# A change to a kernel

A Trainium2 kernel in Tile. Each change is traced through the code before it is run; then its result is given, and at the end why.

## The reference

~~~python
import jax, jax.numpy as jnp
from jax import lax
import numpy as np
D_MODEL = 1024
BATCH = 1
SEQ = 1024
DEPTH = 2
N_HEADS = 8
N_KV_HEADS = 2
HEAD_DIM = 64
ATTN_WIDTH = N_HEADS * HEAD_DIM
KV_WIDTH = N_KV_HEADS * HEAD_DIM
WINDOW = 128
ROT_DIM = HEAD_DIM // 4
ROPE_THETA = 500000.0
HGRN_HEADS = 4
HGRN_HEAD_DIM = 128
HGRN_WIDTH = HGRN_HEADS * HGRN_HEAD_DIM
CHUNK = 64
NORM_EPS = 1e-6
MASK_VALUE = -1e30
SPLITS = (ATTN_WIDTH, KV_WIDTH, KV_WIDTH, ATTN_WIDTH,
          HGRN_WIDTH, HGRN_WIDTH, HGRN_WIDTH, HGRN_WIDTH,
          D_MODEL, D_MODEL)
IN_WIDTH = 2 * ATTN_WIDTH + 2 * KV_WIDTH + 4 * HGRN_WIDTH + 2 * D_MODEL
kernel_name = 'hybrid_swa_sink_hgrn2_gated_merge'
def rms_norm(x, w):
    xf = x.astype(jnp.float32)
    y = xf * lax.rsqrt(jnp.mean(xf * xf, axis=-1, keepdims=True) + NORM_EPS)
    return (y * w.astype(jnp.float32)).astype(x.dtype)
def partial_rope(x, positions):
    half = ROT_DIM // 2
    inv_freq = jnp.power(ROPE_THETA, -jnp.arange(half, dtype=jnp.float32) * (2.0 / ROT_DIM))
    ang = positions.astype(jnp.float32)[..., None] * inv_freq
    cos = jnp.cos(ang)[:, :, None, :]
    sin = jnp.sin(ang)[:, :, None, :]
    xr = x[..., :ROT_DIM].astype(jnp.float32)
    x1, x2 = xr[..., :half], xr[..., half:]
    rot = jnp.concatenate([x1 * cos - x2 * sin, x2 * cos + x1 * sin], axis=-1)
    return jnp.concatenate([rot.astype(x.dtype), x[..., ROT_DIM:]], axis=-1)
def sliding_window_attention(q, k, v, sinks):
    B, T = q.shape[0], q.shape[1]
    nb = T // WINDOW
    G = N_HEADS // N_KV_HEADS
    qb = q.astype(jnp.float32).reshape(B, nb, WINDOW, N_KV_HEADS, G, HEAD_DIM) * (HEAD_DIM ** -0.5)
    def band(a):
        a = a.astype(jnp.float32).reshape(B, nb, WINDOW, N_KV_HEADS, HEAD_DIM)
        prev = jnp.pad(a[:, :-1], ((0, 0), (1, 0), (0, 0), (0, 0), (0, 0)))
        return jnp.concatenate([prev, a], axis=2)
    kb, vb = band(k), band(v)
    blk = jnp.arange(nb)[:, None]
    qpos = blk * WINDOW + jnp.arange(WINDOW)[None, :]
    kpos = (blk - 1) * WINDOW + jnp.arange(2 * WINDOW)[None, :]
    delta = qpos[:, :, None] - kpos[:, None, :]
    mask = (delta >= 0) & (delta < WINDOW) & (kpos[:, None, :] >= 0)
    s = jnp.einsum('bnqhgd,bnkhd->bhgnqk', qb, kb)
    s = jnp.where(mask, s, MASK_VALUE)
    sink = sinks.astype(jnp.float32).reshape(N_KV_HEADS, G)[None, :, :, None, None, None]
    m = jnp.maximum(jnp.max(s, axis=-1, keepdims=True), sink)
    p = jnp.exp(s - m)
    p = p / (jnp.sum(p, axis=-1, keepdims=True) + jnp.exp(sink - m))
    o = jnp.einsum('bhgnqk,bnkhd->bnqhgd', p, vb)
    return o.reshape(B, T, ATTN_WIDTH)
def hgrn2_recurrence(q, k, v, logf):
    B, T, H, Dk = q.shape
    Dv = v.shape[-1]
    n = T // CHUNK
    def chunks(a):
        return a.reshape(B, n, CHUNK, H, a.shape[-1]).transpose(1, 0, 3, 2, 4)
    causal = jnp.tril(jnp.ones((CHUNK, CHUNK), dtype=bool))[:, :, None]
    def step(S, blk):
        qc, kc, vc, gc = blk
        G = jnp.cumsum(gc, axis=-2)
        diff = G[:, :, :, None, :] - G[:, :, None, :, :]
        decay = jnp.exp(jnp.where(causal, diff, MASK_VALUE))
        scores = jnp.einsum('bhtd,bhsd,bhtsd->bhts', qc, kc, decay)
        o = (jnp.einsum('bhts,bhsv->bhtv', scores, vc)
             + jnp.einsum('bhtd,bhdv->bhtv', qc * jnp.exp(G), S))
        G_end = G[:, :, -1:, :]
        S = (S * jnp.exp(G_end)[:, :, 0, :, None]
             + jnp.einsum('bhsd,bhsv->bhdv', kc * jnp.exp(G_end - G), vc))
        return S, o
    S0 = jnp.zeros((B, H, Dk, Dv), jnp.float32)
    _, o = lax.scan(step, S0, (chunks(q), chunks(k), chunks(v), chunks(logf)))
    return o.transpose(1, 0, 3, 2, 4).reshape(B, T, H, Dv)
def setup_inputs(seed: int = 0) -> dict:
    key = jax.random.key(seed)
    ks = jax.random.split(key, 12)
    f32 = jnp.float32
    x = jax.random.normal(ks[0], (BATCH, SEQ, D_MODEL), f32)
    offsets = jax.random.randint(ks[1], (BATCH, 1), 0, 1024, dtype=jnp.int32)
    positions = (jnp.arange(SEQ, dtype=jnp.int32)[None, :] + offsets).astype(jnp.int32)
    norm_w = 1.0 + 0.02 * jax.random.normal(ks[2], (DEPTH, D_MODEL), f32)
    w_in = jax.random.normal(ks[3], (DEPTH, D_MODEL, IN_WIDTH), f32) * D_MODEL ** -0.5
    attn_sinks = 0.5 * jax.random.normal(ks[4], (DEPTH, N_HEADS), f32)
    hgrn_norm_w = 1.0 + 0.02 * jax.random.normal(ks[5], (DEPTH, HGRN_HEAD_DIM), f32)
    w_up_attn = jax.random.normal(ks[6], (DEPTH, ATTN_WIDTH, D_MODEL), f32) * ATTN_WIDTH ** -0.5
    w_up_hgrn = jax.random.normal(ks[7], (DEPTH, HGRN_WIDTH, D_MODEL), f32) * HGRN_WIDTH ** -0.5
    w_out = jax.random.normal(ks[8], (DEPTH, D_MODEL, D_MODEL), f32) * D_MODEL ** -0.5
    lb_logits = 0.1 * jax.random.normal(ks[9], (DEPTH, HGRN_WIDTH), f32)
    final_norm_w = 1.0 + 0.02 * jax.random.normal(ks[10], (D_MODEL,), f32)
    return {'x': x, 'positions': positions, 'norm_w': norm_w, 'w_in': w_in,
            'attn_sinks': attn_sinks, 'hgrn_norm_w': hgrn_norm_w, 'w_up_attn': w_up_attn,
            'w_up_hgrn': w_up_hgrn, 'w_out': w_out, 'lb_logits': lb_logits,
            'final_norm_w': final_norm_w}
def reference(x, positions, norm_w, w_in, attn_sinks, hgrn_norm_w, w_up_attn, w_up_hgrn,
              w_out, lb_logits, final_norm_w):
    B, T, _ = x.shape
    split_points = [int(s) for s in np.cumsum(SPLITS)[:-1]]
    lb_soft = jax.nn.softmax(lb_logits.astype(jnp.float32), axis=0)
    lb_all = jnp.cumsum(lb_soft, axis=0) - lb_soft[0]
    for layer in range(DEPTH):
        h = rms_norm(x, norm_w[layer])
        proj = h @ w_in[layer]
        (q, k, v, z_attn, q_h, f_h, i_h, g_h, gate_attn, gate_hgrn) = jnp.split(proj, split_points, axis=-1)
        q = partial_rope(q.reshape(B, T, N_HEADS, HEAD_DIM), positions)
        k = partial_rope(k.reshape(B, T, N_KV_HEADS, HEAD_DIM), positions)
        v = v.reshape(B, T, N_KV_HEADS, HEAD_DIM)
        a = sliding_window_attention(q, k, v, attn_sinks[layer]).astype(x.dtype) * jax.nn.silu(z_attn)
        lb = lb_all[layer]
        fx = f_h.astype(jnp.float32)
        logf = jnp.log(lb + (1.0 - lb) * jax.nn.sigmoid(fx))
        kin = (1.0 - lb) * jax.nn.sigmoid(-fx)
        qin = jax.nn.silu(q_h.astype(jnp.float32))
        heads = lambda t: t.reshape(B, T, HGRN_HEADS, HGRN_HEAD_DIM)
        o = hgrn2_recurrence(heads(qin), heads(kin), heads(i_h.astype(jnp.float32)), heads(logf))
        o = o * lax.rsqrt(jnp.mean(o * o, axis=-1, keepdims=True) + NORM_EPS) * hgrn_norm_w[layer].astype(jnp.float32)
        b = o.reshape(B, T, HGRN_WIDTH).astype(x.dtype) * jax.nn.silu(g_h)
        merged = (jax.nn.sigmoid(gate_attn) * (a @ w_up_attn[layer])
                  + jax.nn.sigmoid(gate_hgrn) * (b @ w_up_hgrn[layer]))
        x = x + merged @ w_out[layer]
    return rms_norm(x, final_norm_w)
_drawn_inputs = setup_inputs
def setup_inputs(seed=0):
    import zlib
    import numpy as np
    out = dict(_drawn_inputs(seed))
    spreads = {}
    factors = {'norm_w': 4.126,
     'attn_sinks': 27.08,
     'hgrn_norm_w': 6.191,
     'lb_logits': 8.0,
     'final_norm_w': 8.545}
    for name, (base, spread) in spreads.items():
        noise = np.random.default_rng([zlib.crc32(name.encode()), seed]).standard_normal(out[name].shape)
        drawn = base * np.exp(spread * noise) if base else spread * noise
        out[name] = __import__('jax').numpy.asarray(drawn.astype(out[name].dtype))
    for name, factor in factors.items():
        out[name] = (out[name] * factor).astype(out[name].dtype)
    return out
~~~

## The kernel

This version passes the check below.

~~~python
import math
from contextlib import ExitStack
import numpy as np
import concourse.bass as bass
import concourse.tile as tile
from concourse import mybir
from concourse._compat import with_exitstack
F32 = mybir.dt.float32
F32R = mybir.dt.float32r
I32 = mybir.dt.int32
AF = mybir.ActivationFunctionType
ALU = mybir.AluOpType
AX = mybir.AxisListType
P = 128
T = 1024
D = 1024
DEPTH = 2
NB = T // P
KT = D // P
NH = 8
HD = 64
NHG = 4
EPS = 1e-6
THETA = 500000.0
HALF = 8
IN_W = 5376
OQ, OKV, OZ, OQH, OF, OI, OG, OGA, OGH = 0, 512, 768, 1280, 1792, 2304, 2816, 3328, 4352
NLOW = 5
NSLOT = 38
@with_exitstack
def trunk_kernel(ctx, tc, x, positions, norm_w, w_in, attn_sinks, hgrn_norm_w, w_up_attn,
                 w_up_hgrn, w_out, lb_logits, final_norm_w, c_ident, c_side, c_upper, c_diag, c_lev,
                 c_freq, out):
    nc = tc.nc
    V, S, G, PE = nc.vector, nc.scalar, nc.gpsimd, nc.tensor
    cp = ctx.enter_context(tc.tile_pool(name="cp", bufs=1))
    wp = ctx.enter_context(tc.tile_pool(name="wp", bufs=2))
    sp = ctx.enter_context(tc.tile_pool(name="sp", bufs=NSLOT))
    ap_ = ctx.enter_context(tc.tile_pool(name="ap", bufs=2))
    st = ctx.enter_context(tc.tile_pool(name="st", bufs=3))
    dp = ctx.enter_context(tc.tile_pool(name="dp", bufs=1, space=bass.MemoryType.DRAM))
    pj = ctx.enter_context(tc.tile_pool(name="pj", bufs=3, space=bass.MemoryType.PSUM))
    ps = ctx.enter_context(tc.tile_pool(name="ps", bufs=5, space=bass.MemoryType.PSUM))
    def slot(shape, name, dt=F32):
        return sp.tile(shape, dt, tag="slot", name=name)
    def bank(shape, name):
        return ps.tile(shape, F32, tag="bank", name=name)
    def bcast_row(row, nm):
        t = slot([P, D], nm)
        nc.sync.dma_start(t, row.rearrange("(o d) -> o d", o=1).broadcast_to([P, D]))
        return t
    junk = cp.tile([P, D], F32, name="junk")
    def load_x(b, L):
        xn = slot([P, D], f"x_{L}_{b}")
        nc.sync.dma_start(xn, (x[0] if L == 0 else xd)[b * P:(b + 1) * P])
        return xn
    def load_chunk(w, c0, nm, k=KT, wide=False):
        raw = slot([P, k, P], f"wr_{nm}") if wide else wp.tile([P, k, P], F32, tag="wraw", name=f"wr_{nm}")
        nc.sync.dma_start(raw, w[:, c0:c0 + P].rearrange("(k p) c -> p k c", p=P))
        return raw
    xns = [load_x(b, 0) for b in range(2)]
    wb = bcast_row(norm_w[0], "nw_0")
    ident = cp.tile([P, P], F32, name="ident")
    nc.sync.dma_start(ident, c_ident)
    qkv = [(OKV, 1.0)] + [(OQ + j * P, HD ** -0.5) for j in range(4)] + [(OKV + P, 1.0)]
    raws = [load_chunk(w_in[0], qkv[j][0], f"a0_{j}", wide=j > 1) for j in range(4)]
    xns += [load_x(b, 0) for b in range(2, NB)]
    xd = dp.tile([T, D], F32, name="xd")
    def rsqrt(ssum, n, scale, nm):
        ms = st.tile([P, NB], F32, tag="ms", name=f"ms_{nm}")[:, :n]
        V.tensor_scalar(out=ms, in0=ssum, scalar1=scale, scalar2=EPS, op0=ALU.mult, op1=ALU.add)
        yi = st.tile([P, NB], I32, tag="yi", name=f"yi_{nm}")[:, :n]
        V.tensor_scalar(out=yi, in0=ms.bitcast(I32), scalar1=1, scalar2=None, op0=ALU.logical_shift_right)
        y = st.tile([P, NB], F32, tag="y", name=f"y_{nm}")[:, :n]
        V.tensor_scalar(out=y.bitcast(I32), in0=yi, scalar1=-1.0, scalar2=float(0x5F3759DF),
                        op0=ALU.mult, op1=ALU.add)
        t = st.tile([P, NB], F32, tag="yt", name=f"yt_{nm}")[:, :n]
        for _ in range(3):
            V.tensor_tensor(out=t, in0=y, in1=y, op=ALU.mult)
            V.scalar_tensor_tensor(out=t, in0=t, scalar=-0.5, in1=ms, op0=ALU.mult, op1=ALU.mult)
            V.scalar_tensor_tensor(out=y, in0=t, scalar=1.5, in1=y, op0=ALU.add, op1=ALU.mult)
        return y
    def split_w(raw, nm, shape):
        hi = wp.tile(shape, F32R, tag="whi", name=f"whi_{nm}")
        lo = wp.tile(shape, F32R, tag="wlo", name=f"wlo_{nm}")
        S.copy(hi, raw)
        V.tensor_tensor(out=lo, in0=raw, in1=hi.bitcast(F32), op=ALU.subtract)
        return hi, lo
    def chunk(w, c0, nm, k=KT):
        return split_w(load_chunk(w, c0, nm, k), nm, [P, k, P])
    def proj3(acc, terms):
        n = len(terms)
        for i, (lh, ll, rh, rl) in enumerate(terms):
            PE.matmul(acc, lhsT=ll, rhs=rh, start=i == 0, stop=False)
            PE.matmul(acc, lhsT=lh, rhs=rl, start=False, stop=False)
            PE.matmul(acc, lhsT=lh, rhs=rh, start=False, stop=i == n - 1)
    class HT:
        def __init__(self, nm):
            self.hi = [[slot([P, 2, 512], f"hh_{nm}_{a}_{j}", F32R) for j in range(KT // 2)] for a in range(2)]
            self.lo = [[slot([P, 2, 512], f"hl_{nm}_{a}_{j}", F32R) for j in range(KT // 2)] for a in range(2)]
        def half(self, a, k):
            return self.hi[a][k // 2][:, k % 2], self.lo[a][k // 2][:, k % 2]
        def block(self, b, k):
            a, o = b // 4, (b % 4) * P
            h, l = self.half(a, k)
            return h[:, o:o + P], l[:, o:o + P]
    def norm_scale(xs, wb, nm, pin=False):
        keep = tc.keep_in_program_order if pin else lambda ins: ins
        n = len(xs)
        ss = st.tile([P, NB], F32, tag="ss", name=f"ss_{nm}")[:, :n]
        for j in range(n):
            keep(S.activation(junk, xs[j], AF.Square, accum_out=ss[:, j:j + 1]))
        r = rsqrt(ss, n, 1.0 / D, nm)
        for j in range(n):
            keep(V.scalar_tensor_tensor(out=xs[j], in0=xs[j], scalar=r[:, j:j + 1], in1=wb, op0=ALU.mult,
                                        op1=ALU.mult))
            yield xs[j]
    def norm_blocks(xs, wb, hT, b0, nm):
        norm_turn(norm_scale(xs, wb, nm), hT, b0, nm)
    def norm_turn(ys, hT, b0, nm):
        for b, y in enumerate(ys, b0):
            a, o = b // 4, (b % 4) * P
            for g in range(2):
                tp = bank([P, 4, P], f"tp_{nm}_{b}_{g}")
                for j in range(4):
                    k = 4 * g + j
                    PE.transpose(tp[:, j], y[:, k * P:(k + 1) * P], ident)
                for j in range(2):
                    kp = 2 * g + j
                    hi = hT.hi[a][kp][:, :, o:o + P]
                    S.copy(hi, tp[:, 2 * j:2 * j + 2])
                    V.tensor_tensor(out=hT.lo[a][kp][:, :, o:o + P], in0=tp[:, 2 * j:2 * j + 2],
                                    in1=hi.bitcast(F32), op=ALU.subtract)
    def colsA(wh, wl, hT, nm, use, groups):
        for a, o, n in groups:
            acc = pj.tile([P, n], F32, tag="pj", name=f"pj_{nm}_{a}_{o}")
            terms = []
            for k in range(KT):
                h, l = hT.half(a, k)
                terms.append((wh[:, k], wl[:, k], h[:, o:o + n], l[:, o:o + n]))
            proj3(acc, terms)
            use(a, slice(o, o + n), slice(a * 512 + o, a * 512 + o + n), acc)
    H0, H1 = (0, 0, 512), (1, 0, 512)
    def projA(w, c0, hT, nm, use):
        wh, wl = chunk(w, c0, nm)
        colsA(wh, wl, hT, nm, use, [H0, H1])
    def split_slot(raw, nm, shape):
        hi = slot(shape, f"wh_{nm}", F32R)
        lo = slot(shape, f"wl_{nm}", F32R)
        S.copy(hi, raw)
        V.tensor_tensor(out=lo, in0=raw, in1=hi.bitcast(F32), op=ALU.subtract)
        return hi, lo
    def split_rows(w, c0, n, nm, first=0):
        g = 1024 // n
        res = {}
        for k in range(0, KT, g):
            raw = wp.tile([P, g, n], F32, tag="wraw", name=f"wr_{nm}_{k}")
            nc.sync.dma_start(raw, w[k * P:(k + g) * P, c0:c0 + n].rearrange("(k p) c -> p k c", p=P))
            hi, lo = (split_w if k < first else split_slot)(raw, f"{nm}_{k}", [P, g, n])
            for j in range(g):
                res[k + j] = (hi[:, j], lo[:, j])
        return res
    hT = HT("0")
    for L in range(DEPTH):
        wi = w_in[L]
        tr = []
        def a_chunk(j, w, groups):
            if len(tr) == j:
                tr.append(slot([P, T], f"tr_{L}_{j}"))
            def use(a, o, t, acc):
                S.activation(tr[j][:, t], acc, AF.Copy, scale=qkv[j][1])
            colsA(w[0], w[1], hT, f"a{L}_{j}", use, groups)
        if L == 0:
            hT = HT("0")
            norm_blocks(xns[0:2], wb, hT, 0, "n0_0")
            aw = [split_w(raws[j], f"a0_{j}", [P, KT, P]) for j in range(2)]
            aw += [split_slot(raws[j], f"a0_{j}", [P, KT, P]) for j in range(2, 4)]
            ys = list(norm_scale(xns[2:4], wb, "n0_2", True))
            for j in range(4):
                a_chunk(j, aw[j], [(0, 0, 256)])
            norm_turn(ys, hT, 2, "n0_2")
            ys = list(norm_scale(xns[4:6], wb, "n0_4", True))
            for j in range(4):
                a_chunk(j, aw[j], [(0, 256, 256)])
            norm_turn(ys, hT, 4, "n0_4")
            norm_blocks(xns[6:8], wb, hT, 6, "n0_6")
            for j in range(4):
                a_chunk(j, aw[j], [H1])
            done = 4
            side = cp.tile([P, 2, P], F32, name="side")
            nc.sync.dma_start(side, c_side)
            upper = cp.tile([P, P], I32, name="upper")
            nc.sync.dma_start(upper, c_upper)
            never = cp.tile([P, 1], F32, name="never")
            G.memset(never, -1e30)
            mdiag = cp.tile([P, 32], F32, name="mdiag")
            nc.sync.dma_start(mdiag, c_diag)
            mlev = cp.tile([P, NLOW, 32], I32, name="mlev")
            nc.sync.dma_start(mlev, c_lev)
            freq = cp.tile([P, HALF], F32, name="freq")
            nc.sync.dma_start(freq, c_freq)
            posi = cp.tile([P, NB], I32, name="posi")
            nc.sync.dma_start(posi, positions.rearrange("o (b p) -> p (o b)", p=P))
            sink = cp.tile([P, DEPTH, NH], F32, name="sink")
            nc.sync.dma_start(sink, attn_sinks.rearrange("(o l) h -> o l h", o=1).broadcast_to([P, DEPTH, NH]))
            hnw = cp.tile([P, DEPTH], F32, name="hnw")
            nc.sync.dma_start(hnw, hgrn_norm_w.rearrange("l p -> p l"))
            lbl = cp.tile([P, DEPTH, NHG], F32, name="lbl")
            nc.sync.dma_start(lbl, lb_logits.rearrange("l (h p) -> p l h", p=P))
            lbm = cp.tile([P, NHG], F32, name="lbm")
            tc.keep_in_program_order(V.tensor_tensor(out=lbm, in0=lbl[:, 0], in1=lbl[:, 1], op=ALU.max))
            lbe = cp.tile([P, DEPTH, NHG], F32, name="lbe")
            for l in range(DEPTH):
                V.tensor_tensor(out=lbe[:, l], in0=lbl[:, l], in1=lbm, op=ALU.subtract)
            S.activation(lbe, lbe, AF.Exp)
            lbs = cp.tile([P, NHG], F32, name="lbs")
            V.tensor_tensor(out=lbs, in0=lbe[:, 0], in1=lbe[:, 1], op=ALU.add)
            V.reciprocal(lbs, lbs)
            lsm = cp.tile([P, DEPTH, NHG], F32, name="lsm")
            for l in range(DEPTH):
                V.tensor_tensor(out=lsm[:, l], in0=lbe[:, l], in1=lbs, op=ALU.mult)
            lb = cp.tile([P, DEPTH, NHG], F32, name="lb")
            V.tensor_tensor(out=lb[:, 0], in0=lsm[:, 0], in1=lsm[:, 0], op=ALU.subtract)
            lbc = cp.tile([P, NHG], F32, name="lbc")
            V.tensor_tensor(out=lbc, in0=lsm[:, 0], in1=lsm[:, 1], op=ALU.add)
            V.tensor_tensor(out=lb[:, 1], in0=lbc, in1=lsm[:, 0], op=ALU.subtract)
            oml = cp.tile([P, DEPTH, NHG], F32, name="oml")
            V.tensor_scalar(out=oml, in0=lb, scalar1=-1.0, scalar2=1.0, op0=ALU.mult, op1=ALU.add)
            posf = cp.tile([P, NB], F32, name="posf")
            tc.keep_in_program_order(V.tensor_copy(posf, posi))
            ang = cp.tile([P, NB, HALF], F32, name="ang")
            for b in range(NB):
                V.tensor_scalar(out=ang[:, b], in0=freq, scalar1=posf[:, b:b + 1], scalar2=None, op0=ALU.mult)
            nrn = cp.tile([P, NB, HALF], F32, name="nrn")
            big = 1.5 * 2.0 ** 23
            V.tensor_scalar(out=nrn, in0=ang, scalar1=1.0 / (2.0 * math.pi), scalar2=None, op0=ALU.mult)
            V.tensor_scalar(out=nrn, in0=nrn, scalar1=big, scalar2=None, op0=ALU.add)
            V.tensor_scalar(out=nrn, in0=nrn, scalar1=-big, scalar2=None, op0=ALU.add)
            rest = 2.0 * math.pi
            for bits in (2, 8, 8, 24):
                if bits == 24:
                    c = float(np.float32(rest))
                else:
                    e = math.floor(math.log2(rest))
                    q = 2.0 ** (e - (7 if bits == 8 else 7))
                    c = math.floor(rest / q) * q
                V.scalar_tensor_tensor(out=ang, in0=nrn, scalar=-c, in1=ang, op0=ALU.mult, op1=ALU.add)
                rest -= c
            V.tensor_scalar(out=ang, in0=ang, scalar1=3.1415925, scalar2=-3.1415925, op0=ALU.min, op1=ALU.max)
            cosn = slot([P, NB, P], "cosn")
            G.memset(cosn, 1.0)
            sinn = slot([P, NB, P], "sinn")
            G.memset(sinn, 0.0)
            S.activation(sinn[:, :, HALF:2 * HALF], ang, AF.Sin)
            S.activation(nrn, ang, AF.Sin, scale=0.5)
            V.tensor_scalar(out=sinn[:, :, 0:HALF], in0=sinn[:, :, HALF:2 * HALF], scalar1=-1.0, scalar2=None,
                            op0=ALU.mult)
            V.tensor_copy(sinn[:, :, HD:HD + 2 * HALF], sinn[:, :, 0:2 * HALF])
            V.tensor_tensor(out=nrn, in0=nrn, in1=nrn, op=ALU.mult)
            for j in (0, HALF, HD, HD + HALF):
                V.tensor_scalar(out=cosn[:, :, j:j + HALF], in0=nrn, scalar1=-2.0, scalar2=1.0, op0=ALU.mult,
                                op1=ALU.add)
            cosT = cp.tile([P, T], F32, name="cosT")
            sinT = cp.tile([P, T], F32, name="sinT")
            for src, dst in ((cosn, cosT), (sinn, sinT)):
                for g in range(2):
                    tp = bank([P, 4, P], f"tt_{g}")
                    for j in range(4):
                        PE.transpose(tp[:, j], src[:, 4 * g + j], ident)
                    S.copy(dst[:, g * 512:(g + 1) * 512], tp.rearrange("p j t -> p (j t)"))
            other = cp.tile([P, T], F32, name="other")
            G.memset(other, 0.0)
            scT = cp.tile([P, NB, P], F32, name="scT")
            G.memset(scT, 0.0)
        else:
            aw = [chunk(wi, qkv[j][0], f"a{L}_{j}") for j in range(2)]
            for j in range(2):
                a_chunk(j, aw[j], [H0])
            norm_blocks(xnl, wb, hT, 4, f"n{L}_1")
            for j in range(2):
                a_chunk(j, aw[j], [H1])
            done = 2
        def rotate(raw, nm):
            for r in range(2):
                for j in range(2):
                    o = r * HD + j * HALF
                    i = r * HD + (1 - j) * HALF
                    G.dma_start(other[o:o + HALF], raw[i:i + HALF])
            y = slot([P, T], f"y_{nm}")
            V.tensor_tensor(out=y, in0=raw, in1=cosT, op=ALU.mult)
            V.tensor_tensor(out=other, in0=other, in1=sinT, op=ALU.mult)
            V.tensor_tensor(out=y, in0=y, in1=other, op=ALU.add)
            return y
        LO, HI = slice(0, HD), slice(HD, P)
        qs, ks = [None] * 4, [None] * 2
        def stack(j):
            y = rotate(tr[j], f"{L}_{j}")
            if j == 0:
                for g in range(2):
                    ks[g] = [slot([P, T], f"ks_{L}_{g}_{r}", F32R) for r in range(2)]
                for g, (own, far) in enumerate(((LO, HI), (HI, LO))):
                    hi, lo = ks[g][1 - g], ks[g][g]
                    S.copy(hi[own], y[own])
                    V.tensor_tensor(out=lo[own], in0=y[own], in1=hi[own].bitcast(F32), op=ALU.subtract)
                    G.dma_start(lo[far], hi[own])
                    G.dma_start(hi[far], lo[own])
            else:
                qs[j - 1] = [slot([P, T], f"qs_{L}_{j}_{r}", F32R) for r in range(2)]
                ql = slot([P, T], f"ql_{L}_{j}", F32R)
                for r, (own, far) in enumerate(((LO, HI), (HI, LO))):
                    q = qs[j - 1][r]
                    S.copy(q[own], y[own])
                    V.tensor_tensor(out=ql[own], in0=y[own], in1=q[own].bitcast(F32), op=ALU.subtract)
                    G.dma_start(q[far], ql[own])
        for j in range(done):
            stack(j)
        for j in range(done, 6):
            a_chunk(j, chunk(wi, qkv[j][0], f"a{L}_{j}"), [H0, H1])
            if j < 5:
                stack(j)
        vn = slot([P, NB, P], f"vn_{L}")
        def turn_v():
            for g in range(2):
                tp = bank([P, 4, P], f"tv_{L}_{g}")
                for j in range(4):
                    PE.transpose(tp[:, j], tr[5][:, (4 * g + j) * P:(4 * g + j + 1) * P], ident)
                S.copy(vn[:, 4 * g:4 * g + 4], tp)
        zs = [[slot([P, 2, 512], f"z_{L}_{a}_{j}") for j in range(2)] for a in range(2)]
        zdone, adone = set(), [0, 0]
        probs = {}
        def z(j, w, a):
            def use(a, o, t, acc):
                n = adone[a] * P
                out = zs[a][j // 2][:, j % 2]
                if n:
                    S.activation(acc[:, :n], acc[:, :n], AF.Silu)
                    V.tensor_tensor(out=out[:, :n], in0=acc[:, :n], in1=out[:, :n], op=ALU.mult)
                if n < 512:
                    S.activation(out[:, n:], acc[:, n:], AF.Silu)
                zdone.add((j, a))
            colsA(w[0], w[1], hT, f"z{L}_{j}", use, [(a, 0, 512)])
        def scores(b):
            nm = f"{L}_{b}"
            f = 0 if b else 1
            mx = st.tile([P, NH], F32, tag="mx", name=f"mx_{nm}")
            sm = st.tile([P, NH], F32, tag="sm", name=f"sm_{nm}")
            es = st.tile([P, NH], F32, tag="es", name=f"es_{nm}")
            pr = slot([P, NH, P], f"pr_{nm}")
            qc = slice(b * P, (b + 1) * P)
            kc = slice((b - 1 + f) * P, (b + 1) * P)
            for g in range(2):
                scs = [bank([P, 2, 2, P], f"sc_{nm}_{g}_{r}") for r in range(2)]
                for i in range(2):
                    for r in range(2):
                        PE.matmul(scs[r][:, i, f:].rearrange("p t k -> p (t k)"), lhsT=qs[2 * g + i][r][:, qc],
                                  rhs=ks[g][r][:, kc], start=True, stop=False)
                    for r, own in enumerate((LO, HI)):
                        PE.matmul(scs[r][:, i, f:].rearrange("p t k -> p (t k)"), lhsT=qs[2 * g + i][r][own, qc],
                                  rhs=ks[g][1 - r][own, kc], start=False, stop=True)
                for r in range(2):
                    pv = pr[:, 4 * g:4 * g + 4].rearrange("p (i r) k -> p i r k", r=2)[:, :, r]
                    S.copy(pv, scs[r][:, :, 1])
                    V.copy_predicated(pv, upper.unsqueeze(1).broadcast_to([P, 2, P]),
                                      scs[r][:, :, 0] if b else never.unsqueeze(2).broadcast_to([P, 2, P]))
                V.tensor_reduce(out=mx[:, 4 * g:4 * g + 4], in_=pr[:, 4 * g:4 * g + 4], axis=AX.X, op=ALU.max)
            V.tensor_tensor(out=mx, in0=mx, in1=sink[:, L], op=ALU.max)
            V.tensor_tensor(out=es, in0=sink[:, L], in1=mx, op=ALU.subtract)
            V.tensor_scalar(out=mx, in0=mx, scalar1=-1.0, scalar2=None, op0=ALU.mult)
            S.activation(es, es, AF.Exp)
            for h in range(NH):
                S.activation(pr[:, h], pr[:, h], AF.Exp, bias=mx[:, h:h + 1], accum_out=sm[:, h:h + 1])
            V.tensor_tensor(out=sm, in0=sm, in1=es, op=ALU.add)
            V.reciprocal(sm, sm)
            V.tensor_tensor(out=pr, in0=pr, in1=sm.unsqueeze(2).broadcast_to([P, NH, P]), op=ALU.mult)
            probs[b] = pr
        def values(b):
            nm = f"{L}_{b}"
            pr = probs.pop(b)
            av = bank([P, 4, P], f"av_{nm}")
            for g in range(2):
                tp = bank([P, 2, 2, P], f"tp_{nm}_{g}")
                for j in range(4):
                    PE.transpose(tp[:, j % 2, j // 2], pr[:, 4 * g + j], ident)
                pT = slot([P, 2, 4, P], f"pT_{nm}_{g}")
                for pt in ([0, 1] if b else [1]):
                    V.tensor_tensor(out=pT[:, pt], in0=tp.rearrange("p r i q -> p (r i) q"),
                                    in1=side[:, pt].unsqueeze(1).broadcast_to([P, 4, P]), op=ALU.mult)
                for pt in ([0, 1] if b else [1]):
                    for r in range(2):
                        PE.matmul(av[r * HD:(r + 1) * HD, 2 * g:2 * g + 2].rearrange("p h q -> p (h q)"),
                                  lhsT=vn[:, b if pt else b - 1, g * HD:(g + 1) * HD],
                                  rhs=pT[:, pt, 2 * r:2 * r + 2].rearrange("p h q -> p (h q)"),
                                  start=pt == 0 or b == 0, stop=pt == 1)
            a, o = b // 4, (b % 4) * P
            for j in range(2):
                z = zs[a][j][:, :, o:o + P]
                n = [(2 * j + i, a) in zdone for i in range(2)]
                if n[0] == n[1]:
                    n = [n[0]]
                for i, have in enumerate(n):
                    c = slice(i, i + 1 if len(n) > 1 else 2)
                    if have:
                        V.tensor_tensor(out=z[:, c], in0=av[:, 2 * j:2 * j + 2][:, c], in1=z[:, c], op=ALU.mult)
                    else:
                        S.copy(z[:, c], av[:, 2 * j:2 * j + 2][:, c])
            adone[a] += 1
        for u in range(NB):
            if u % 2 == 0:
                zw = chunk(wi, OZ + u // 2 * P, f"z{L}_{u // 2}")
            z(u // 2, zw, u % 2)
            if u == 0:
                turn_v()
            if u > 1:
                values(u - 2)
            scores(u)
        def split_act(src, nm):
            res = []
            for a in range(2):
                row = []
                for j in range(2):
                    hi = slot([P, 2, 512], f"{nm}h_{a}_{j}", F32R)
                    lo = slot([P, 2, 512], f"{nm}l_{a}_{j}", F32R)
                    S.copy(hi, src[a][j])
                    V.tensor_tensor(out=lo, in0=src[a][j], in1=hi.bitcast(F32), op=ALU.subtract)
                    row.append((hi, lo))
                res.append(row)
            return res
        bt = [[None] * 2 for _ in range(2)]
        for h in range(NHG):
            nm = f"{L}_{h}"
            if h == NHG - 1:
                asp = split_act(zs, f"a{L}")
            f1 = slot([P, T], f"f1_{nm}")
            R = slot([P, T], f"R_{nm}")
            Q = slot([P, T], f"Q_{nm}")
            gs = slot([P, T], f"gs_{nm}")
            def use_f(a, o, t, acc):
                S.activation(f1[:, t], acc, AF.Sigmoid)
                S.activation(R[:, t], acc, AF.Sigmoid, scale=-1.0)
            def use_q(a, o, t, acc):
                S.activation(Q[:, t], acc, AF.Silu)
            def use_g(a, o, t, acc):
                S.activation(gs[:, t], acc, AF.Silu)
            projA(wi, OF + h * P, hT, f"f{nm}", use_f)
            if h:
                finish_head()
            if h == 0:
                values(NB - 2)
            projA(wi, OQH + h * P, hT, f"qh{nm}", use_q)
            if h == 0:
                values(NB - 1)
                wis = split_rows(wi, OI, 512, f"i{L}")
                it = [slot([P, NB, P], f"i_{L}_{j}") for j in range(NHG)]
                for b in range(NB):
                    acc = pj.tile([P, 512], F32, tag="pj", name=f"pi_{L}_{b}")
                    proj3(acc, [hT.block(b, k) + wis[k] for k in range(KT)])
                    for j in range(NHG):
                        if j % 2:
                            S.copy(it[j][:, b], acc[:, j * P:(j + 1) * P])
                        else:
                            V.tensor_copy(it[j][:, b], acc[:, j * P:(j + 1) * P])
            V.tensor_scalar(out=f1, in0=f1, scalar1=oml[:, L, h:h + 1], scalar2=lb[:, L, h:h + 1],
                            op0=ALU.mult, op1=ALU.add)
            V.tensor_scalar(out=R, in0=R, scalar1=oml[:, L, h:h + 1], scalar2=None, op0=ALU.mult)
            def low(lv):
                for c in range(NB):
                    for q in range(4):
                        o = c * P + q * 32
                        PE.matmul(lv[q * 32:(q + 1) * 32, c], lhsT=R[:, o:o + 32], rhs=Q[:, o:o + 32],
                                  start=True, stop=True)
            tab = slot([P, T], f"tab_{nm}")
            F = f1
            off = 0
            def grow(hh):
                nonlocal F, off
                n = T // (2 * hh)
                Fv = F[:, 0:2 * n].rearrange("p (n j) -> p n j", j=2)
                Qv = Q.rearrange("p (n j e) -> p n j e", j=2, e=hh)
                Rv = R.rearrange("p (n j e) -> p n j e", j=2, e=hh)
                V.tensor_tensor(out=Qv[:, :, 1], in0=Qv[:, :, 1], in1=Fv[:, :, 0:1].broadcast_to([P, n, hh]),
                                op=ALU.mult)
                V.tensor_tensor(out=Rv[:, :, 0], in0=Rv[:, :, 0], in1=Fv[:, :, 1:2].broadcast_to([P, n, hh]),
                                op=ALU.mult)
                Fn = tab[:, off:off + n]
                V.tensor_tensor(out=Fn, in0=Fv[:, :, 0], in1=Fv[:, :, 1], op=ALU.mult)
                off += n
                F = Fn
            acc = ap_.tile([P, NB, 32], F32, tag="acc", name=f"acc_{nm}", bufs=1)
            lvs = bank([P, 2, NB, 32], f"lv_{nm}_0")
            low(lvs[:, 0])
            V.tensor_tensor(out=Q, in0=Q, in1=f1, op=ALU.mult)
            V.tensor_tensor(out=acc, in0=lvs[:, 0], in1=mdiag.unsqueeze(1).broadcast_to([P, NB, 32]), op=ALU.mult)
            for lv in range(NLOW):
                j = (lv + 1) % 2
                if j == 0:
                    lvs = bank([P, 2, NB, 32], f"lv_{nm}_{lv + 1}")
                low(lvs[:, j])
                V.copy_predicated(acc, mlev[:, lv].unsqueeze(1).broadcast_to([P, NB, 32]), lvs[:, j])
                grow(1 << lv)
            for q in range(4):
                G.tensor_copy(scT[q * 32:(q + 1) * 32, :, q * 32:(q + 1) * 32], acc[q * 32:(q + 1) * 32])
            l32 = bank([P, NB, 32], f"l32_{nm}")
            for c in range(NB):
                for q in (0, 2):
                    o = c * P + q * 32
                    PE.matmul(l32[q * 32:(q + 1) * 32, c], lhsT=R[:, o:o + 32], rhs=Q[:, o + 32:o + 64],
                              start=True, stop=True)
            for q in (0, 2):
                S.copy(scT[q * 32:(q + 1) * 32, :, (q + 1) * 32:(q + 2) * 32], l32[q * 32:(q + 1) * 32])
            grow(32)
            l64 = bank([P, NB, 64], f"l64_{nm}")
            for c in range(NB):
                o = c * P
                PE.matmul(l64[0:64, c], lhsT=R[:, o:o + 64], rhs=Q[:, o + 64:o + 128], start=True, stop=True)
            S.copy(scT[0:64, :, 64:128], l64[0:64])
            grow(64)
            kn = slot([P, NB, P], f"kn_{nm}")
            for g in range(2):
                tp = bank([P, 4, P], f"tn_{nm}_{g}")
                for j in range(4):
                    PE.transpose(tp[:, j], R[:, (4 * g + j) * P:(4 * g + j + 1) * P], ident)
                S.copy(kn[:, 4 * g:4 * g + 4], tp)
            SS = slot([P, NB, P], f"S_{nm}")
            for g in range(2):
                kv = bank([P, 4, P], f"kv_{nm}_{g}")
                n = 4 if g == 0 else 3
                for j in range(n):
                    c = 4 * g + j
                    PE.matmul(kv[:, j], lhsT=kn[:, c], rhs=it[h][:, c], start=True, stop=True)
                for j in range(n):
                    c = 4 * g + j
                    if c == 0:
                        V.tensor_copy(SS[:, 1], kv[:, 0])
                    else:
                        V.scalar_tensor_tensor(out=SS[:, c + 1], in0=SS[:, c], scalar=F[:, c:c + 1],
                                               in1=kv[:, j], op0=ALU.mult, op1=ALU.add)
            ot = slot([P, NB, P], f"o_{nm}")
            so = st.tile([P, NB], F32, tag="so", name=f"so_{nm}")
            pos_ = []
            for g in range(2):
                po = bank([P, 4, P], f"po_{nm}_{g}")
                for j in range(4):
                    c = 4 * g + j
                    PE.matmul(po[:, j], lhsT=scT[:, c], rhs=it[h][:, c], start=True, stop=c == 0)
                    if c:
                        PE.matmul(po[:, j], lhsT=Q[:, c * P:(c + 1) * P], rhs=SS[:, c], start=False, stop=True)
                S.copy(ot[:, 4 * g:4 * g + 4], po)
                sq = tab[:, 0:512].rearrange("p (j v) -> p j v", j=4)
                S.activation(sq, ot[:, 4 * g:4 * g + 4], AF.Square)
                V.tensor_reduce(out=so[:, 4 * g:4 * g + 4], in_=sq, axis=AX.X, op=ALU.add)
            ro = rsqrt(so, NB, 1.0 / P, f"o{nm}")
            V.tensor_tensor(out=ot, in0=ot, in1=ro.unsqueeze(2).broadcast_to([P, NB, P]), op=ALU.mult)
            projA(wi, OG + h * P, hT, f"g{nm}", use_g)
            def finish_head(h=h, nm=nm, ot=ot, gs=gs):
                for a in range(2):
                    if h % 2 == 0:
                        bt[a][h // 2] = slot([P, 2, 512], f"b_{L}_{a}_{h // 2}")
                    tp = bank([P, 4, P], f"tb_{nm}_{a}")
                    for j in range(4):
                        PE.transpose(tp[:, j], ot[:, 4 * a + j], ident)
                    V.scalar_tensor_tensor(out=bt[a][h // 2][:, h % 2], in0=tp.rearrange("p j q -> p (j q)"),
                                           scalar=hnw[:, L:L + 1], in1=gs[:, a * 512:(a + 1) * 512],
                                           op0=ALU.mult, op1=ALU.mult)
        def up_chunk(w, m, nm):
            raw = wp.tile([P, 4, 2 * P], F32, tag="wraw", name=f"wr_{nm}")
            nc.sync.dma_start(raw, w[:, m * P:(m + 2) * P].rearrange("(k p) c -> p k c", p=P))
            return split_w(raw, nm, [P, 4, 2 * P])
        def up(a, j, w, src, dst, nm):
            acc = pj.tile([P, 512], F32, tag="pj", name=f"pu_{nm}")
            c = slice(j * P, (j + 1) * P)
            proj3(acc, [(w[0][:, k, c], w[1][:, k, c], src[a][k // 2][0][:, k % 2], src[a][k // 2][1][:, k % 2])
                        for k in range(4)])
            S.copy(dst, acc)
        u1 = [slot([P, T], f"u1_{L}_{m}") for m in range(KT)]
        for m in range(0, KT, 2):
            w = up_chunk(w_up_attn[L], m, f"ua{L}_{m}")
            for j in range(2):
                for a in range(2):
                    up(a, j, w, asp, u1[m + j][:, a * 512:(a + 1) * 512], f"ua{L}_{m + j}_{a}")
            if m == 0:
                finish_head()
        bsp = split_act(bt, f"b{L}")
        u2 = [[slot([P, 2, 512], f"u2_{L}_{a}_{j}") for j in range(4)] for a in range(2)]
        for a in range(2):
            for m in range(0, KT, 2):
                w = up_chunk(w_up_hgrn[L], m, f"uh{L}_{a}_{m}")
                for j in range(2):
                    up(a, j, w, bsp, u2[a][m // 2][:, j], f"uh{L}_{a}_{m + j}")
        mg = [[None] * KT for _ in range(2)]
        for m in range(KT):
            def use_a(a, o, t, acc, m=m):
                S.activation(acc, acc, AF.Sigmoid)
                V.tensor_tensor(out=u1[m][:, t], in0=acc, in1=u1[m][:, t], op=ALU.mult)
            def use_h(a, o, t, acc, m=m):
                u = u2[a][m // 2][:, m % 2]
                S.activation(acc, acc, AF.Sigmoid)
                V.tensor_tensor(out=u, in0=acc, in1=u, op=ALU.mult)
                V.tensor_tensor(out=u, in0=u, in1=u1[m][:, t], op=ALU.add)
                g = slot([P, 2, 512], f"mg_{L}_{m}_{a}", F32R)
                S.copy(g[:, 0], u)
                V.tensor_tensor(out=g[:, 1], in0=u, in1=g[:, 0].bitcast(F32), op=ALU.subtract)
                mg[a][m] = g
            projA(wi, OGA + m * P, hT, f"ga{L}_{m}", use_a)
            projA(wi, OGH + m * P, hT, f"gh{L}_{m}", use_h)
        last = L == DEPTH - 1
        def load_wo(n, nm):
            return split_rows(w_out[L], n * 512, 512, f"o{L}_{n}_{nm}", 0 if n else 4)
        if last:
            wo = [load_wo(0, "l")]
            xns = [load_x(b, L) for b in range(4)]
            wo.append(load_wo(1, "l"))
            wb = bcast_row(final_norm_w, "fnw")
            def part(b, n, acc, ks):
                a, o = b // 4, (b % 4) * P
                for k in ks:
                    lh, ll = mg[a][k][:, 0, o:o + P], mg[a][k][:, 1, o:o + P]
                    PE.matmul(acc, lhsT=ll, rhs=wo[n][k][0], start=k == 0, stop=False)
                    PE.matmul(acc, lhsT=lh, rhs=wo[n][k][1], start=False, stop=False)
                    PE.matmul(acc, lhsT=lh, rhs=wo[n][k][0], start=False, stop=k == KT - 1)
            sums = {}
            def add(b, n, acc):
                xn = xns[b][:, n * 512:(n + 1) * 512]
                V.tensor_tensor(out=xn, in0=acc, in1=xn, op=ALU.add)
                if n == 0:
                    sums[b] = st.tile([P, 2], F32, tag="fs", name=f"fs_{b}", bufs=5)
                S.activation(junk[:, n * 512:(n + 1) * 512], xn, AF.Square, accum_out=sums[b][:, n:n + 1])
            def finish(b):
                V.tensor_tensor(out=sums[b][:, 0:1], in0=sums[b][:, 0:1], in1=sums[b][:, 1:2], op=ALU.add)
                r = rsqrt(sums[b][:, 0:1], 1, 1.0 / D, f"fin_{b}")
                for n in range(2):
                    c = slice(n * 512, (n + 1) * 512)
                    V.scalar_tensor_tensor(out=xns[b][:, c], in0=xns[b][:, c], scalar=r, in1=wb[:, c],
                                           op0=ALU.mult, op1=ALU.mult)
                    nc.sync.dma_start(out[0, b * P:(b + 1) * P, c], xns[b][:, c])
            accs = [pj.tile([P, 512], F32, tag="pj", name=f"po_{L}_{j}_0") for j in range(3)]
            accs.append(bank([P, 512], f"po_{L}_3_0"))
            for k in range(0, KT, 2):
                for b in range(4):
                    part(b, 0, accs[b], (k, k + 1))
            for b in range(4):
                add(b, 0, accs[b])
            for b in range(NB):
                if b > 3:
                    xns.append(load_x(b, L))
                for n in ([1] if b < 4 else [0, 1]):
                    acc = pj.tile([P, 512], F32, tag="pj", name=f"po_{L}_{b}_{n}")
                    part(b, n, acc, range(KT))
                    add(b, n, acc)
                finish(b)
        else:
            wb = bcast_row(norm_w[L + 1], f"nw_{L + 1}")
            hT = HT(f"{L + 1}")
            for a in range(2):
                xns = [load_x(4 * a + j, L) for j in range(4)]
                for n in range(2):
                    accs = [pj.tile([P, 512], F32, tag="pj", name=f"po_{L}_{a}_{n}_{j}") for j in range(3)]
                    accs.append(bank([P, 512], f"po_{L}_{a}_{n}_3"))
                    for k in range(0, KT, 2):
                        nm = f"o{L}_{a}_{n}_{k}"
                        raw = wp.tile([P, 2, 512], F32, tag="wraw", name=f"wr_{nm}")
                        nc.sync.dma_start(raw, w_out[L][k * P:(k + 2) * P, n * 512:(n + 1) * 512]
                                          .rearrange("(k p) c -> p k c", p=P))
                        wh, wl = split_w(raw, nm, [P, 2, 512])
                        for j in range(4):
                            for i in range(2):
                                lh = mg[a][k + i][:, 0, j * P:(j + 1) * P]
                                ll = mg[a][k + i][:, 1, j * P:(j + 1) * P]
                                PE.matmul(accs[j], lhsT=ll, rhs=wh[:, i], start=k + i == 0, stop=False)
                                PE.matmul(accs[j], lhsT=lh, rhs=wl[:, i], start=False, stop=False)
                                PE.matmul(accs[j], lhsT=lh, rhs=wh[:, i], start=False, stop=k + i == KT - 1)
                    for j in range(4):
                        xn = xns[j][:, n * 512:(n + 1) * 512]
                        V.tensor_tensor(out=xn, in0=accs[j], in1=xn, op=ALU.add)
                    if (a, n) == (1, 0):
                        norm_blocks(xnl, wb, hT, 0, f"n{L + 1}_0")
                for j in range(4):
                    b = 4 * a + j
                    nc.sync.dma_start(xd[b * P:(b + 1) * P], xns[j])
                xnl = xns
def _constants():
    p = np.arange(P)
    past = p[:, None] > p[None, :]
    side = np.stack([past, ~past], axis=1).astype(np.float32)
    upper = (p[None, :] > p[:, None]).astype(np.int32)
    s, t = (p % 32)[:, None], np.arange(32)[None, :]
    diag = (s == t).astype(np.float32)
    lev = np.stack([(s // (2 * h) == t // (2 * h)) & (s % (2 * h) < h) & (t % (2 * h) >= h)
                    for h in (1, 2, 4, 8, 16)], axis=1).astype(np.int32)
    freq = np.power(np.float32(THETA), -np.arange(HALF, dtype=np.float32) * np.float32(2.0 / 16)).astype(np.float32)
    return {"c_ident": np.eye(P, dtype=np.float32), "c_side": side, "c_upper": upper, "c_diag": diag, "c_lev": lev,
            "c_freq": np.ascontiguousarray(np.broadcast_to(freq, (P, HALF)))}
_INS = ["x", "positions", "norm_w", "w_in", "attn_sinks", "hgrn_norm_w", "w_up_attn", "w_up_hgrn",
        "w_out", "lb_logits", "final_norm_w"]
_OUTS = [((1, T, D), "float32")]
def kernel(**inputs):
    import concourse.bacc as _bacc
    from concourse.bass_utils import run_bass_kernel_spmd as _run
    nc = _bacc.Bacc("TRN2", target_bir_lowering=False, num_devices=1)
    given = {n: inputs[n] for n in _INS}
    given.update(_constants())
    arrays, args = {}, []
    for name, a in given.items():
        a = np.ascontiguousarray(a)
        arrays[f"in_{name}_dram"] = a
        args.append(nc.dram_tensor(f"in_{name}_dram", a.shape, mybir.dt.from_np(a.dtype), kind="ExternalInput").ap())
    for i, (shape, dtype) in enumerate(_OUTS):
        dt = mybir.dt.from_np(np.dtype(dtype))
        args.append(nc.dram_tensor(f"out_{i}_dram", shape, dt, kind="ExternalOutput").ap())
    with tile.TileContext(nc) as tc:
        trunk_kernel(tc, *args)
    r = _run(nc, [arrays], core_ids=[0])
    return r.results[0]["out_0_dram"]
~~~

## The check

Each version is built for the chip and then run in the instruction-level simulator with its race detector on. The run must end, and the outputs must be finite and agree with the reference within bounds. A version can fail by a data race, a semaphore race, a deadlock, NaN or inf, wrong values, a read of memory that it has not written, or a refusal by the build. The simulator fills memory that was never written with NaN and refuses most reads of bytes that still belong to an earlier tile. Tile gives a tile its slot at its first write; tiles of one tag take their slots in the order in which the code first writes them, while other ready work may be reordered; a deadlock over slots is found when the kernel is built.

## Change 1, to the kernel above

~~~diff
--- before.py
+++ after.py
@@ -62,7 +62,8 @@
     wb = bcast_row(norm_w[0], "nw_0")
     ident = cp.tile([P, P], F32, name="ident")
     nc.sync.dma_start(ident, c_ident)
-    qkv = [(OKV, 1.0)] + [(OQ + j * P, HD ** -0.5) for j in range(4)] + [(OKV + P, 1.0)]
+    qkv = [(OQ + j * P, HD ** -0.5) for j in range(4)]
+    qkv = [(OKV, 1.0)] + qkv[:2] + [(OKV + P, 1.0)] + qkv[2:]
     raws = [load_chunk(w_in[0], qkv[j][0], f"a0_{j}", wide=j > 1) for j in range(4)]
     xns += [load_x(b, 0) for b in range(2, NB)]
     xd = dp.tile([T, D], F32, name="xd")
@@ -268,8 +269,9 @@
                     for j in range(4):
                         PE.transpose(tp[:, j], src[:, 4 * g + j], ident)
                     S.copy(dst[:, g * 512:(g + 1) * 512], tp.rearrange("p j t -> p (j t)"))
-            other = cp.tile([P, T], F32, name="other")
-            G.memset(other, 0.0)
+            other = [cp.tile([P, T], F32, name=f"other_{j}") for j in range(2)]
+            for j in range(2):
+                G.memset(other[j], 0.0)
             scT = cp.tile([P, NB, P], F32, name="scT")
             G.memset(scT, 0.0)
         else:
@@ -280,51 +282,54 @@
             for j in range(2):
                 a_chunk(j, aw[j], [H1])
             done = 2
-        def rotate(raw, nm):
-            for r in range(2):
-                for j in range(2):
-                    o = r * HD + j * HALF
-                    i = r * HD + (1 - j) * HALF
-                    G.dma_start(other[o:o + HALF], raw[i:i + HALF])
-            y = slot([P, T], f"y_{nm}")
-            V.tensor_tensor(out=y, in0=raw, in1=cosT, op=ALU.mult)
-            V.tensor_tensor(out=other, in0=other, in1=sinT, op=ALU.mult)
-            V.tensor_tensor(out=y, in0=y, in1=other, op=ALU.add)
-            return y
         LO, HI = slice(0, HD), slice(HD, P)
-        qs, ks = [None] * 4, [None] * 2
+        qs, ks = [], []
+        others, vn = {}, slot([P, NB, P], f"vn_{L}")
+        def partner(j):
+            if j != 3:
+                others[j] = other[j % 2]
+                for r in range(2):
+                    for i in range(2):
+                        o = r * HD + i * HALF
+                        e = r * HD + (1 - i) * HALF
+                        nc.sync.dma_start(others[j][o:o + HALF], tr[j][e:e + HALF])
+                return
+            for g in range(2):
+                tp = bank([P, 4, P], f"tv_{L}_{g}")
+                for i in range(4):
+                    PE.transpose(tp[:, i], tr[3][:, (4 * g + i) * P:(4 * g + i + 1) * P], ident)
+                S.copy(vn[:, 4 * g:4 * g + 4], tp)
         def stack(j):
-            y = rotate(tr[j], f"{L}_{j}")
+            if j == 3:
+                return
+            y, o = slot([P, T], f"y_{L}_{j}"), others[j]
+            G.tensor_tensor(out=y, in0=tr[j], in1=cosT, op=ALU.mult)
+            V.tensor_tensor(out=o, in0=o, in1=sinT, op=ALU.mult)
+            V.tensor_tensor(out=y, in0=y, in1=o, op=ALU.add)
             if j == 0:
-                for g in range(2):
-                    ks[g] = [slot([P, T], f"ks_{L}_{g}_{r}", F32R) for r in range(2)]
                 for g, (own, far) in enumerate(((LO, HI), (HI, LO))):
+                    ks.append([slot([P, T], f"ks_{L}_{g}_{r}", F32R) for r in range(2)])
                     hi, lo = ks[g][1 - g], ks[g][g]
                     S.copy(hi[own], y[own])
                     V.tensor_tensor(out=lo[own], in0=y[own], in1=hi[own].bitcast(F32), op=ALU.subtract)
-                    G.dma_start(lo[far], hi[own])
-                    G.dma_start(hi[far], lo[own])
+                    nc.sync.dma_start(lo[far].bitcast(F32), hi[own].bitcast(F32))
+                    nc.sync.dma_start(hi[far].bitcast(F32), lo[own].bitcast(F32))
             else:
-                qs[j - 1] = [slot([P, T], f"qs_{L}_{j}_{r}", F32R) for r in range(2)]
+                qs.append([slot([P, T], f"qs_{L}_{j}_{r}", F32R) for r in range(2)])
                 ql = slot([P, T], f"ql_{L}_{j}", F32R)
-                for r, (own, far) in enumerate(((LO, HI), (HI, LO))):
-                    q = qs[j - 1][r]
+                for q, own, far in ((qs[-1][0], LO, HI), (qs[-1][1], HI, LO)):
                     S.copy(q[own], y[own])
                     V.tensor_tensor(out=ql[own], in0=y[own], in1=q[own].bitcast(F32), op=ALU.subtract)
-                    G.dma_start(q[far], ql[own])
+                    nc.sync.dma_start(q[far].bitcast(F32), ql[own].bitcast(F32))
+        todo = list(range(6))
         for j in range(done):
-            stack(j)
+            partner(j)
         for j in range(done, 6):
             a_chunk(j, chunk(wi, qkv[j][0], f"a{L}_{j}"), [H0, H1])
-            if j < 5:
-                stack(j)
-        vn = slot([P, NB, P], f"vn_{L}")
-        def turn_v():
-            for g in range(2):
-                tp = bank([P, 4, P], f"tv_{L}_{g}")
-                for j in range(4):
-                    PE.transpose(tp[:, j], tr[5][:, (4 * g + j) * P:(4 * g + j + 1) * P], ident)
-                S.copy(vn[:, 4 * g:4 * g + 4], tp)
+            for i in range(2):
+                if todo[0] < j:
+                    stack(todo.pop(0))
+            partner(j)
         zs = [[slot([P, 2, 512], f"z_{L}_{a}_{j}") for j in range(2)] for a in range(2)]
         zdone, adone = set(), [0, 0]
         probs = {}
@@ -408,11 +413,12 @@
             if u % 2 == 0:
                 zw = chunk(wi, OZ + u // 2 * P, f"z{L}_{u // 2}")
             z(u // 2, zw, u % 2)
-            if u == 0:
-                turn_v()
-            if u > 1:
-                values(u - 2)
-            scores(u)
+            while todo and u == 0:
+                stack(todo.pop(0))
+            if u > 2:
+                values(u - 3)
+            if u:
+                scores(u - 1)
         def split_act(src, nm):
             res = []
             for a in range(2):
@@ -445,9 +451,11 @@
             if h:
                 finish_head()
             if h == 0:
-                values(NB - 2)
+                values(NB - 3)
+                scores(NB - 1)
             projA(wi, OQH + h * P, hT, f"qh{nm}", use_q)
             if h == 0:
+                values(NB - 2)
                 values(NB - 1)
                 wis = split_rows(wi, OI, 512, f"i{L}")
                 it = [slot([P, NB, P], f"i_{L}_{j}") for j in range(NHG)]
~~~

### Trace

1. Hunks in order.
- Hunk 1: `qkv` is reordered to K (0), Q0 (1), Q1 (2), V (3), Q2 (4), Q3 (5). `raws`, `aw` and `tr` follow these indices.
- Hunk 2: `other` becomes two `cp` tiles `other_0`, `other_1`, each [128, 1024] fp32 and zeroed on GpSimd.
- Hunk 3: `rotate` is split into `partner(j)` (row-swap DMAs into `other[j % 2]` on `nc.sync`, or V transposes into `vn` for j = 3) and `stack(j)`. The cos multiply moves to GpSimd. The hi/lo DMAs move to `nc.sync` with F32 bitcasts. `qs` and `ks` grow by append. `todo` drives the calls to `stack`.
- Hunk 4: in the `u` loop the rest of `todo` is stacked at u = 0, `values(u - 3)` and `scores(u - 1)` are delayed by one, and `turn_v` is removed.
- Hunk 5: head 0 runs `values(NB - 3)`, `scores(NB - 1)`, and later `values(NB - 2)`, `values(NB - 1)`.

2. Do the indices stay consistent? `tr[3]` is the projection at `OKV + P` with scale 1.0, which is V, and `partner(3)` transposes `tr[3]`. `todo.pop(0)` yields 0 to 5 in order and `stack(3)` returns at once. So `qs` is appended for j = 1, 2, 4, 5, which gives Q0..Q3 in `qs[0..3]`, as `qs[2 * g + i]` expects. `ks.append` precedes `ks[g]` in each trip. The indexing holds.

3. The two `other` buffers in layer 0, where `done = 4`. The loop `for j in range(done): partner(j)` runs before any `stack`:
- `partner(0)`: `others[0] = other[0]`. Four DMAs write rows 0-7, 8-15, 64-71 and 72-79 from `tr[0]` (K) rows 8-15, 0-7, 72-79 and 64-71.
- `partner(1)`: `others[1] = other[1]`, filled from `tr[1]` (Q0).
- `partner(2)`: `2 % 2 = 0`, so `others[2] = other[0]`. The same four row ranges are written from `tr[2]` (Q1).
- `partner(3)`: transposes into `vn`.

Does anything read `other[0]` between `partner(0)` and `partner(2)`? No traced line does. The first reader is `V.tensor_tensor(out=o, in0=o, in1=sinT, op=ALU.mult)` in `stack(0)`, reached only in the loop `for j in range(done, 6)`. `others[0]` and `others[2]` name one tile object, not two slots of a tag.

4. Is the double write a race? The Trainium skill, "DMA: Bandwidth & Descriptors", states that DMAs on one queue are not ordered by the queue. Both sets write the same named tile, though, and Tile tracks write-after-write on a tile and places the wait. The second write lands after the first, and the reader waits for the second. The access is ordered, and K's partner rows are gone before they are used.

5. Layer 0, j = 4. After `a_chunk(4)`, `todo[0] = 0 < 4` gives `stack(0)`, then `1 < 4` gives `stack(1)`.
- `stack(0)`: `y = tr[0] * cosT`, `o = other[0] * sinT` with Q1's swapped rows (scaled by 1/8), then `y += o`. On rows 0-15 and 64-79 the key gets K·cos plus Q1-partner·sin instead of K-partner·sin. `ks` is wrong in 16 of 64 dims of both KV heads. The angles reach position × 1.0 radians for the first frequency, so sin is of order one there.
- `stack(1)` reads `other[1]`, which holds Q0's partner rows, and is correct.
- `partner(4)` then overwrites `other[0]` from `tr[4]` (Q2).

6. Layer 0, j = 5. `todo = [2, 3, 4, 5]`. `stack(2)` reads `other[0]`, which now holds Q2's partner rows, so Q1 is rotated with Q2's data. It also multiplies `other[0]` by `sinT` in place. `stack(3)` returns. `partner(5)` fills `other[1]`. At u = 0, `stack(4)` reads `other[0]`, already multiplied once, so Q2 gets a sin² term. `stack(5)` is correct. K, Q1 and Q2 are wrong in layer 0, and K enters every head's scores.

7. Layer 1, `done = 2`. `partner(0)` and `partner(1)` fill both buffers.
- j = 2: `stack(0)`, `stack(1)`, then `partner(2)` writes `other[0]` after `stack(0)` has read it.
- j = 3: `stack(2)`; then `3 < 3` is false; `partner(3)`.
- j = 4: `stack(3)` returns; `partner(4)` writes `other[0]`.
- j = 5: `stack(4)`; `partner(5)` writes `other[1]`.
- u = 0: `stack(5)`.

Each buffer is consumed before it is refilled, so this layer is right in itself but inherits a wrong `xd`.

8. Finiteness. Rows outside 0-15 and 64-79 of both buffers are zeroed by `G.memset(other[j], 0.0)` and multiplied by zero rows of `sinT`. The substituted rows are finite projections. The softmax subtracts the row maximum including the sink, so the wrong scores give finite probabilities. No NaN arises and no unwritten byte is read.

9. Operand legality. `G.tensor_tensor(out=y, in0=tr[j], in1=cosT)` has all three operands in SBUF, which GpSimd may use. Its neighbours on that engine are memsets and copies of other tiles. The Trainium skill, "DMA: Bandwidth & Descriptors", says a float32r destination always casts and a cast needs GpSimd. The new `.bitcast(F32)` on both sides makes each `nc.sync` DMA a plain fp32 copy. The partner DMAs are fp32 to fp32 over 8 partitions. Whether the build accepts F32R matmul operands written through an F32 view, the Trainium skill does not say, so a small chance of refusal stays open.

10. The delayed attention schedule. `scores` runs for 0..6 in the loop and 7 at head 0. `values` runs for 0..4 in the loop, then 5, 6 and 7. Each `probs.pop(b)` follows its `scores(b)`: `values(0)` at u = 3, `values(7)` after `scores(7)`. `vn` is written in `partner(3)` before `values(0)`. At u = 1 `scores(0)` finds all four `qs`. For `z`: at u = 4, `adone[0] = 1`, so chunk 2 multiplies columns 0-127, which `values(0)` copied since (2, 0) was not in `zdone`. At u = 6, `adone[0] = 3`, which matches copies by `values(0..2)`. `values(4)` onward finds all of `zdone`. The bookkeeping adapts.

11. Space and slots. `cp` grows by 4096 bytes per partition. The 38 slots take 152 KiB, `wp` 24 KiB, and `junk`, `cosT`, `sinT`, `scT` and the two `other` tiles 24 KiB. That is 200 KiB, plus about 1 KiB for `acc`, under 4 KiB of small constants and about 1 KiB of `st`, against about 208 KiB.
In bytes: 204800 + 1024 + about 3900 + about 1200 = about 210900 against about 212800, a margin near 2 KiB.
Slot peak in layer 0 at `stack(0)`: hT 16, `tr[0,1,2,4]` 4, `vn` 1, `y` 1, `ks` 4, in total 26. At u = 0: hT 16, `ks` 4, `qs` 8, `vn`, one `zs` pair, `y`, `ql` and `tr[5]`, about 34. At head 0: hT 16, `ks` 4, `qs` 8, `vn` 1, `zs` 4, `f1` and `R` 2, `pr` 5 and 6, and `pT`, which reaches 38. `values(5)` frees `pT` and `pr_5` before `pr_7` is needed, so it is tight but no cycle is shown.

12. Weighing. A refusal for space or a slot deadlock is possible, as both margins are thin, but neither follows from the printed lines. The overwrite of `other[0]` by `partner(2)` before `stack(0)`, and by `partner(4)` before `stack(2)`, is certain on every schedule, ordered and finite. It corrupts the rotary dims of K, Q1 and Q2 in layer 0. The forecast is finite outputs outside the bounds.

Verdict before the run: it gives wrong values (chance of passing: 4 in 100).

### Result

The version gave wrong values.

~~~text
output 0 (1, 1024, 1024): relative error 6.563e-01 (under 2e-2 is asked for); farthest at (0, 537, 879): 19.825355529785156 for -12.25185775756836
~~~

## Trying a fix

Steps 3 to 6 already found the fault behind relative error 6.563e-01, where output (0, 537, 879) is 19.825355529785156 for -12.25185775756836. A repair must place `stack(j - 2)` before `partner(j)`; a third buffer would need 4096 bytes, above the margin in step 11.

~~~diff
--- before.py
+++ after.py
@@ -324,4 +324,6 @@
         todo = list(range(6))
         for j in range(done):
+            if j > 1:
+                stack(todo.pop(0))
             partner(j)
         for j in range(done, 6):
~~~

In layer 0 `stack(0)` now precedes `partner(2)`, and `stack(1)` precedes `partner(3)`. The next loop runs `stack(2)` before `partner(4)` and `stack(4)` before `partner(5)`, so each buffer is read before its refill. Layer 1 has `done` = 2 and is unchanged. No tile is added. The slot order changes, with `ks` and `qs[0]` now before `vn`, but `tr[0]` and `tr[1]` end sooner. A small risk remains of a slot deadlock or of a second value fault that the first hid. Chance of passing: 93 in 100.

The patched version passed the check.

The pass confirms that the patch cures the fault; the patched version was not run on a chip. The fill by `partner(2)` now waits for `stack(0)` to use the buffer. "must place `stack(j - 2)` before `partner(j)`" is too broad: j = 3 fills no buffer, and at j = 5 the last reader of `other[1]` is `stack(1)`. Calling only `stack(0)` early, with `if j == 2`, would mend the order too: `stack(1)` and `stack(2)` would then both run before `partner(4)`. Moving `partner(2)` behind `stack(0)` in the j = 4 trip alone would not, since `partner(4)` would still overwrite `other[0]` before `stack(2)`.

## Why change 1 failed

The rule that decides the case comes from `others[j] = other[j % 2]`: five chunks (j = 0, 1, 2, 4, 5) share two buffers, so `stack` has to consume a buffer before `partner` refills it. The single `other` of the original was filled and used inside one `rotate` call. A chip would rotate with the same wrong rows, since the fault is program order.

The trace in hindsight. The forecast was right. Step 3 decided it; steps 5 and 6 followed it to K, Q1 and Q2.

Step 11's sums stand. The count at `stack(0)`, "in total 26", holds for the failing version, and so does "reaches 38" at head 0: 16 + 4 + 8 + 1 + 4 + 2 + 2 + 1 = 38, with one `pT` live.

The runs settle what steps 9 and 11 left open: the build accepted the F32 bitcast DMAs into F32R tiles, the space and the slots. The patched version, whose first writes come in another order, was accepted too, and its pass bears out the schedule of step 10.

To carry over. When a fill and its use are split into separate calls over a few named buffers chosen by index, run the call order by hand for each branch (here `done = 4` and `done = 2`) and check that every buffer is read before it is refilled.
